# A change to a kernel

A Trainium2 kernel in Tile. Each change is traced through the code before it is run; then its result is given, and at the end why.

## The inputs

From the reference program:

~~~python
D_MODEL = 2048
BATCH = 1
SEQ = 512
DEPTH = 1
D_MIX = D_MODEL
NSA_WIDTH = D_MIX // 2
NSA_HEAD_DIM = 64
NSA_HEADS = NSA_WIDTH // NSA_HEAD_DIM
NSA_KV_HEADS = 4
NSA_GROUP = NSA_HEADS // NSA_KV_HEADS
NSA_KV_WIDTH = NSA_KV_HEADS * NSA_HEAD_DIM
CMP_BLOCK = 32
CMP_STRIDE = 16
CMP_HIDDEN = 4 * NSA_HEAD_DIM
SEL_BLOCK = 64
SEL_TOP = 8
SEL_BONUS = 1.0e4
WINDOW = 512
Q_BLOCK = 128
HGRN_WIDTH = D_MIX - NSA_WIDTH
HGRN_HEAD_DIM = 128
HGRN_HEADS = HGRN_WIDTH // HGRN_HEAD_DIM
HGRN_CHUNK = 64
EPS = 1e-6
NEG_INF = -1e30
IN_SPLITS = [NSA_WIDTH] + [NSA_KV_WIDTH] * 6 + [3 * NSA_HEADS, NSA_WIDTH] + [HGRN_WIDTH] * 4
D_IN = sum(IN_SPLITS)
kernel_name = "hymba_nsa_hgrn2_layer"
_drawn_inputs = setup_inputs
def setup_inputs(seed: int = 0) -> dict:
    key = jax.random.key(seed)
    ks = jax.random.split(key, 16)
    nrm = lambda k, shape, s: jax.random.normal(k, shape, dtype=jnp.float32) * s
    gain = lambda k, shape: 1.0 + nrm(k, shape, 0.02)
    return {
        "x": nrm(ks[0], (BATCH, SEQ, D_MODEL), 1.0),
        "norm_in": gain(ks[1], (DEPTH, D_MODEL)),
        "w_in": nrm(ks[2], (DEPTH, D_MODEL, D_IN), D_MODEL ** -0.5),
        "cmp_pe_k": nrm(ks[3], (DEPTH, CMP_BLOCK, NSA_HEAD_DIM), 0.1),
        "cmp_w1_k": nrm(ks[4], (DEPTH, CMP_BLOCK * NSA_HEAD_DIM, CMP_HIDDEN), (CMP_BLOCK * NSA_HEAD_DIM) ** -0.5),
        "cmp_w2_k": nrm(ks[5], (DEPTH, CMP_HIDDEN, NSA_HEAD_DIM), CMP_HIDDEN ** -0.5),
        "cmp_pe_v": nrm(ks[6], (DEPTH, CMP_BLOCK, NSA_HEAD_DIM), 0.1),
        "cmp_w1_v": nrm(ks[7], (DEPTH, CMP_BLOCK * NSA_HEAD_DIM, CMP_HIDDEN), (CMP_BLOCK * NSA_HEAD_DIM) ** -0.5),
        "cmp_w2_v": nrm(ks[8], (DEPTH, CMP_HIDDEN, NSA_HEAD_DIM), CMP_HIDDEN ** -0.5),
        "lower_bounds": nrm(ks[9], (DEPTH + 1, HGRN_WIDTH), 0.1),
        "nsa_out_norm": gain(ks[10], (DEPTH, NSA_WIDTH)),
        "hgrn_out_norm": gain(ks[11], (DEPTH, HGRN_WIDTH)),
        "w_out": nrm(ks[12], (DEPTH, D_MIX, D_MODEL), D_MIX ** -0.5),
        "final_norm": gain(ks[13], (D_MODEL,)),
    }
def setup_inputs(seed=0):
    import zlib
    import numpy as np
    out = dict(_drawn_inputs(seed))
    spreads = {}
    factors = {'norm_in': 2.769,
     'cmp_pe_k': 8.0,
     'nsa_out_norm': 32.608,
     'hgrn_out_norm': 31.459,
     'final_norm': 7.692,
     'cmp_pe_v': 4.57}
    for name, (base, spread) in spreads.items():
        noise = np.random.default_rng([zlib.crc32(name.encode()), seed]).standard_normal(out[name].shape)
        drawn = base * np.exp(spread * noise) if base else spread * noise
        out[name] = __import__('jax').numpy.asarray(drawn.astype(out[name].dtype))
    for name, factor in factors.items():
        out[name] = (out[name] * factor).astype(out[name].dtype)
    return out
~~~

## The kernel

This version passes the check below. Parts that the changes do not touch are left out, as marked.

~~~python
from contextlib import ExitStack
import numpy as np
import concourse.bass as bass
import concourse.tile as tile
from concourse import mybir
from concourse._compat import with_exitstack
from concourse.masks import make_identity
FP32 = mybir.dt.float32
F32R = mybir.dt.float32r
I32 = mybir.dt.int32
AF = mybir.ActivationFunctionType
ALU = mybir.AluOpType
AX = mybir.AxisListType
P = 128
S = 512
D = 2048
NT = S // P
NK = D // P
HEADS = 16
GROUPS = 4
DH = 64
HH = 8
EPS = 1e-6
BIG = 1e30
WCOLS = 1024
WBUF = 3
NSLAB = 40
PJ = 4
AHEAD = 2
KWB = 4
EVA = "AD"
C_Q, C_KC, C_VC, C_KS, C_VS, C_KW, C_VW, C_GT, C_ZA = 0, 1024, 1280, 1536, 1792, 2048, 2304, 2560, 2608
C_QH, C_FH, C_IH, C_ZH = 3632, 4656, 5680, 6704
@with_exitstack
def hymba_layer(ctx: ExitStack, tc: tile.TileContext, x, norm_in, w_in, pe_k, w1_k, w2_k,
                pe_v, w1_v, w2_v, lower_bounds, nsa_norm, hgrn_norm, w_out, final_norm, out):
    nc = tc.nc
    x2 = x.rearrange("b t d -> (b t) d")
    out2 = out.rearrange("b t d -> (b t) d")
    w_in2 = w_in.rearrange("l d c -> (l d) c")
    w_out2 = w_out.rearrange("l d c -> (l d) c")
    const = ctx.enter_context(tc.tile_pool(name="const", bufs=1))
    big = ctx.enter_context(tc.tile_pool(name="big", bufs=1))
    slab = ctx.enter_context(tc.tile_pool(name="slab", bufs=NSLAB))
    small = ctx.enter_context(tc.tile_pool(name="small", bufs=2))
    psum = ctx.enter_context(tc.tile_pool(name="psum", bufs=1, space=bass.MemoryType.PSUM))
    cnt = [0, 0]
    def nm(s):
        cnt[0] += 1
        return f"{s}_{cnt[0]}"
    def sl(dt=FP32):
        return slab.tile([P, 512], dt, name=nm("s"), tag="s")
    def b8(tag, dt=FP32):
        return big.tile([P, 2048], dt, name=nm(tag), tag=tag, bufs=1)
    def b4(tag, bufs, dt=FP32):
        return big.tile([P, WCOLS], dt, name=nm(tag), tag=tag, bufs=bufs)
    def pj():
        return psum.tile([P, 512], FP32, name=nm("pj"), tag="pj", bufs=PJ)
    def ps_lp():
        return psum.tile([P, 512], FP32, name=nm("lp"), tag="lp", bufs=2)
    def ps_tp():
        return psum.tile([P, 512], FP32, name=nm("tp"), tag="tp", bufs=1)
    def ps_ot():
        return psum.tile([P, 512], FP32, name=nm("ot"), tag="ot", bufs=1)
    def sm(n, tag, dt=FP32, bufs=2):
        return small.tile([P, n], dt, name=nm(tag), tag=tag, bufs=bufs)
    def run(*gens):
        st = [[g, t, 0.0] for g, t in gens]
        while st:
            e = min(st, key=lambda e: e[2] / e[1])
            try:
                c = next(e[0])
                e[2] = max([o[2] / o[1] for o in st if o is not e]) * e[1] + 1e-6 if c is None else e[2] + c
            except StopIteration:
                st.remove(e)
    def chain(*gens):
        for g in gens:
            yield from g
    ident = const.tile([P, P], FP32, name="ident")
    make_identity(nc, ident)
    def rsqrt(ss, n, inv, tag, bufs=2):
        a = sm(n, tag + "a", bufs=bufs)
        nc.vector.tensor_scalar(a, ss, inv, EPS, ALU.mult, ALU.add)
        yi = sm(n, tag + "i", I32, bufs=bufs)
        nc.vector.tensor_scalar(yi, a.bitcast(I32), 1, None, ALU.logical_shift_right)
        nc.vector.tensor_scalar(yi, yi, -1, 0x5F3759DF, ALU.mult, ALU.add)
        y = yi.bitcast(FP32)
        t = sm(n, tag + "t", bufs=bufs)
        for _ in range(3):
            nc.vector.tensor_tensor(t, y, y, ALU.mult)
            nc.vector.tensor_tensor(t, t, a, ALU.mult)
            nc.vector.tensor_scalar(t, t, -0.5, 1.5, ALU.mult, ALU.add)
            nc.vector.tensor_tensor(y, y, t, ALU.mult)
        return y
    xt = [[sl() for _ in range(4)] for _ in range(NT)]
    gain_row = b8("hh0")[0:1, :]
    nc.scalar.dma_start(out=gain_row, in_=norm_in)
    for t in range(NT):
        for c in range(4):
            nc.sync.dma_start(out=xt[t][c], in_=x2[t * P:(t + 1) * P, c * 512:(c + 1) * 512])
    rows = const.tile([48, P], FP32, name="rows")
    nc.scalar.dma_start(out=rows[0:16, :], in_=lower_bounds.rearrange("l (h d) -> (l h) d", d=P))
    nc.scalar.dma_start(out=rows[16:32, :], in_=pe_k.rearrange("l (u i) d -> (l u) (i d)", i=2))
    nc.scalar.dma_start(out=rows[32:48, :], in_=pe_v.rearrange("l (u i) d -> (l u) (i d)", i=2))
    ones_row = const.tile([1, P], FP32, name="ones_row")
    nc.vector.memset(ones_row, 1.0)
    gain_ps = []
    for c in range(4):
        g = pj()
        nc.tensor.matmul(g, ones_row, gain_row[:, c * 512:(c + 1) * 512], start=True, stop=True)
        gain_ps.append(g)
    hT_hi = [b8(f"hh{q}", F32R).rearrange("p (k t) -> p k t", k=4) for q in range(4)]
    hT_lo = [b8(f"hl{q}", F32R).rearrange("p (k t) -> p k t", k=4) for q in range(4)]
    hT = [[q[k // 4][:, k % 4, :] for k in range(NK)] for q in (hT_hi, hT_lo)]
    def split(src_ps, hi, lo):
        nc.scalar.copy(hi, src_ps)
        nc.vector.tensor_tensor(lo, src_ps, hi.bitcast(FP32), ALU.subtract)
    for t in range(NT):
        ss4 = sm(4, "ss4")
        for c in range(4):
            junk = sl()
            nc.scalar.activation(junk, xt[t][c], AF.Square, accum_out=ss4[:, c:c + 1])
        ss = sm(1, "ss")
        nc.vector.tensor_reduce(ss, ss4, AX.X, ALU.add)
        rstd = rsqrt(ss, 1, 1.0 / D, "rx")
        for c in range(4):
            nc.vector.scalar_tensor_tensor(xt[t][c], xt[t][c], rstd, gain_ps[c], ALU.mult, ALU.mult)
            tps = ps_lp()
            for k in range(4):
                nc.tensor.transpose(tps[:, k * P:(k + 1) * P], xt[t][c][:, k * P:(k + 1) * P], ident)
            split(tps.rearrange("p (k t) -> p k t", k=4),
                  hT_hi[c][:, :, t * P:(t + 1) * P], hT_lo[c][:, :, t * P:(t + 1) * P])
    colp = ps_tp()
    nc.tensor.transpose(colp[:, 0:48], rows, ident[0:48, 0:48])
    col = const.tile([P, 48], FP32, name="col")
    nc.vector.tensor_copy(col, colp[:, 0:48])
    lbt = const.tile([P, 4, 8], FP32, name="lbt")
    l0, l1 = col[:, 0:8], col[:, 8:16]
    mx = lbt[:, 0]
    nc.vector.tensor_tensor(mx, l0, l1, ALU.max)
    nc.vector.tensor_tensor(lbt[:, 1], l0, mx, ALU.subtract)
    nc.vector.tensor_tensor(lbt[:, 2], l1, mx, ALU.subtract)
    nc.scalar.activation(lbt[:, 1:3], lbt[:, 1:3], AF.Exp)
    nc.vector.tensor_tensor(lbt[:, 2], lbt[:, 2], lbt[:, 1], ALU.add)
    nc.vector.reciprocal(lbt[:, 2], lbt[:, 2])
    nc.vector.tensor_tensor(lbt[:, 0], lbt[:, 1], lbt[:, 2], ALU.mult)
    lbB, lbA = lbt[:, 1], lbt[:, 3]
    nc.vector.tensor_scalar(lbB, lbt[:, 0], -0.5, 0.5, ALU.mult, ALU.add)
    nc.vector.tensor_scalar(lbA, lbt[:, 0], 0.5, 0.5, ALU.mult, ALU.add)
    dist = const.tile([P, 512], FP32, name="dist")
    nc.gpsimd.iota(dist, pattern=[[-1, 512]], base=384, channel_multiplier=1,
                   allow_small_or_imprecise_dtypes=True)
    mbias = const.tile([P, 512], FP32, name="mbias")
    nc.gpsimd.memset(mbias, 0.0)
    nc.gpsimd.affine_select(out=mbias, in_=mbias, pattern=[[-1, 512]], compare_op=ALU.is_ge,
                            fill=BIG, base=384, channel_multiplier=1)
    distc = const.tile([P, NT, 32], FP32, name="distc")
    nc.gpsimd.iota(distc, pattern=[[P, NT], [-16, 32]], base=-31, channel_multiplier=1,
                   allow_small_or_imprecise_dtypes=True)
    maskc = const.tile([P, NT, 32], FP32, name="maskc")
# ... lines 161 to 163 left out
    keepc = const.tile([P, NT, 32], FP32, name="keepc")
    nc.gpsimd.memset(keepc, 1.0)
    nc.gpsimd.affine_select(out=keepc, in_=keepc, pattern=[[P, NT], [-16, 32]], compare_op=ALU.is_ge,
                            fill=0.0, base=-31, channel_multiplier=1)
    hmf = [sl(), sl()]
    hmask = const.tile([P, 8, 128], I32, name="hmask")
    for m in hmf:
        nc.gpsimd.memset(m, 1.0)
    def window(v, h, step, lo, width):
        nc.gpsimd.affine_select(out=v, in_=v, pattern=[[0, 2], [-step, P // step], [0, h]], compare_op=ALU.is_ge,
                                fill=0.0, base=-lo, channel_multiplier=1)
        nc.gpsimd.affine_select(out=v, in_=v, pattern=[[0, 2], [step, P // step], [0, h]], compare_op=ALU.is_ge,
                                fill=0.0, base=lo + width - 1, channel_multiplier=-1)
    for mi, (h, step, lo, width) in enumerate([(1, 2, 0, 1), (2, 4, 0, 2), (4, 8, 2, 2), (4, 8, 0, 2),
                                               (8, 16, 0, 8), (16, 32, 8, 8), (16, 32, 0, 8)]):
        v = hmf[mi // 4][:, (mi % 4) * P:(mi % 4 + 1) * P]
        window(v.rearrange("p (j b h) -> p j b h", j=2, h=h), h, step, lo, width)
    for i in range(2):
        nc.vector.tensor_copy(hmask[:, 4 * i:4 * i + 4, :].rearrange("p a b -> p (a b)"), hmf[i])
    def load_w(src, k0, kt, c0, c, wt=None):
        raw = b4("raw", WBUF)[:, 0:kt * c].rearrange("p (k c) -> p k c", k=kt)
        nc.sync.dma_start(out=raw, in_=src[k0 * P:(k0 + kt) * P, c0:c0 + c].rearrange("(k p) c -> p k c", p=P))
        if wt is None:
            wt = (b4("whi", WBUF, F32R), b4("wlo", WBUF, F32R))
        hi, lo = [w[:, 0:kt * c].rearrange("p (k c) -> p k c", k=kt) for w in wt]
        nc.scalar.copy(hi, raw)
        nc.vector.tensor_tensor(lo, raw, hi.bitcast(FP32), ALU.subtract)
        return hi, lo
    def proj_fm(acc, c0, c):
        n = c // P
        kt = min(8, WCOLS // c)
        acc += [pj() for _ in range(n)]
        mm = 0.215 * 3
        for k0 in range(0, NK, kt):
            hi, lo = load_w(w_in2, k0, kt, c0, c)
            for j in range(n):
                for k in range(kt):
                    kk = k0 + k
                    hh, hl = hT[0][kk], hT[1][kk]
                    wh, wl = hi[:, k, j * P:(j + 1) * P], lo[:, k, j * P:(j + 1) * P]
                    nc.tensor.matmul(acc[j], wh, hh, start=kk == 0, stop=False)
                    nc.tensor.matmul(acc[j], wh, hl, start=False, stop=False)
                    nc.tensor.matmul(acc[j], wl, hh, start=False, stop=kk == NK - 1)
                    if k % 4 == 3 or k == kt - 1:
                        yield mm * (k % 4 + 1)
    def proj_tm(acc, src, aT, c0, c, done=None):
        kt = WCOLS // c
        while NK % kt:
            kt -= 1
        acc += [pj() for _ in range(NT)]
        mm = 0.215 * 3 * c / 512
        for k0 in range(0, NK, kt):
            hi, lo = load_w(src, k0, kt, c0, c)
            for t in range(NT):
                o = acc[t][:, 0:c]
                for k in range(kt):
                    kk = k0 + k
                    ah, al = aT[0][kk][:, t * P:(t + 1) * P], aT[1][kk][:, t * P:(t + 1) * P]
                    nc.tensor.matmul(o, ah, hi[:, k, :], start=kk == 0, stop=False)
                    nc.tensor.matmul(o, al, hi[:, k, :], start=False, stop=False)
                    nc.tensor.matmul(o, ah, lo[:, k, :], start=False, stop=kk == NK - 1)
                if done is not None and k0 + kt == NK:
                    done(t, acc[t])
                yield mm * kt
    def fm_time(c):
        return NK * 0.215 * 3 * c / P
    kc_hi = const.tile([P, P], F32R, name="kc_hi")
    kc_lo = const.tile([P, P], F32R, name="kc_lo")
    vc_bd = [sl() for _ in range(2)]
    for v in vc_bd:
        nc.gpsimd.memset(v, 0.0)
    def blocks(acc, pcol):
        kv = []
        for j in range(2):
            f = sl()
            nc.scalar.copy(f, acc[j])
            e, o = sl(), sl()
            nc.sync.dma_start(out=e[0:64, :], in_=f[0:64, :])
            nc.sync.dma_start(out=e[64:128, 0:511], in_=f[0:64, 1:512])
            nc.sync.dma_start(out=o[0:64, :], in_=f[64:128, :])
            nc.sync.dma_start(out=o[64:128, 0:511], in_=f[64:128, 1:512])
            kv += [e, o]
        blk = [sl() for _ in range(4)]
        for uq in range(4):
            b4_ = blk[uq].rearrange("p (u g n) -> p u g n", u=4, g=4)
            nc.gpsimd.memset(b4_[:, :, :, 31:32], 0.0)
            pe = col[:, pcol + uq * 4:pcol + uq * 4 + 4].unsqueeze(2).broadcast_to([P, 4, 31])
            for g in range(4):
                src = kv[g].rearrange("p (n u two) -> p u n two", u=8, two=2)
                n0 = uq // 2
                sv = src[:, (uq % 2) * 4:(uq % 2) * 4 + 4, n0:n0 + 31, 0]
                nc.vector.tensor_tensor(b4_[:, :, g, 0:31], sv, pe, ALU.add)
        return blk
    def compress(blk, w1, w2, is_k):
        w1h = []
        for u0 in range(0, 16, 4):
            w = b4("raw", WBUF).rearrange("p (u c) -> p u c", u=4)
            nc.sync.dma_start(out=w, in_=w1[0, u0 * P:(u0 + 4) * P, :].rearrange("(u p) c -> p u c", p=P))
            w1h.append(w)
            if u0 == 0:
                w2t = small.tile([P, 2, DH], FP32, name=nm("w2t"), tag="w2t", bufs=2)
                nc.sync.dma_start(out=w2t, in_=w2[0].rearrange("(f p) d -> p f d", p=P))
                h1p = [ps_lp(), ps_lp()]
            for u in range(u0, u0 + 4):
                for hf in range(2):
                    nc.tensor.matmul(h1p[hf][:, 0:P], w[:, u % 4, hf * P:(hf + 1) * P],
                                     blk[u // 4][:, (u % 4) * P:(u % 4 + 1) * P], start=u == 0, stop=u == 15)
            yield 1.7
        h1 = sl()
        a, b = h1[:, 0:256], h1[:, 256:512]
        for hf in range(2):
            nc.scalar.copy(a[:, hf * P:(hf + 1) * P], h1p[hf][:, 0:P])
        nc.vector.tensor_tensor(b, a, a, ALU.mult)
        nc.vector.tensor_scalar(b, b, 0.044715, 1.0, ALU.mult, ALU.add)
        nc.vector.tensor_tensor(b, b, a, ALU.mult)
        nc.scalar.activation(b, b, AF.Tanh, scale=float(np.sqrt(2.0 / np.pi)))
        nc.vector.scalar_tensor_tensor(b, b, 1.0, a, ALU.add, ALU.mult)
        yield 1.0
        cp = ps_tp()
        if is_k:
            for hf in range(2):
                nc.tensor.matmul(cp[0:64, 0:P], w2t[:, hf, :], b[:, hf * P:(hf + 1) * P],
                                 start=hf == 0, stop=hf == 1)
            nc.scalar.mul(kc_hi[0:64, :], cp[0:64, 0:P], 0.5)
            nc.vector.scalar_tensor_tensor(kc_lo[0:64, :], cp[0:64, 0:P], 0.5, kc_hi[0:64, :].bitcast(FP32),
                                           ALU.mult, ALU.subtract)
            for k in (kc_hi, kc_lo):
                nc.sync.dma_start(out=k[64:128, :].bitcast(FP32), in_=k[0:64, :].bitcast(FP32))
        else:
            for hf in range(2):
                nc.tensor.matmul(cp[:, 0:DH], b[:, hf * P:(hf + 1) * P], w2t[:, hf, :],
                                 start=hf == 0, stop=hf == 1)
            vc = small.tile([P, DH], FP32, name="vc", tag="vc", bufs=1)
            nc.scalar.mul(vc, cp[:, 0:DH], 0.5)
            for g in range(4):
                dst = vc_bd[g // 2][:, (g % 2) * 256:(g % 2 + 1) * 256]
                for r in range(4):
                    nc.sync.dma_start(out=dst[r * 32:(r + 1) * 32, r * DH:(r + 1) * DH],
                                      in_=vc[g * 32:(g + 1) * 32, :])
        yield 0.5
    def split_dma(acc_ps, scale, dsts):
        hi, lo = sl(F32R), sl(F32R)
        if scale == 1.0:
            nc.scalar.copy(hi, acc_ps)
            nc.vector.tensor_tensor(lo, acc_ps, hi.bitcast(FP32), ALU.subtract)
        else:
            nc.scalar.mul(hi, acc_ps, scale)
            nc.vector.scalar_tensor_tensor(lo, acc_ps, scale, hi.bitcast(FP32), ALU.mult, ALU.subtract)
        for dst, half_, part, half in dsts:
            src = (hi, lo)[part]
            nc.sync.dma_start(out=dst[half_ * 64:half_ * 64 + 64, :].bitcast(FP32),
                              in_=src[half * 64:half * 64 + 64, :].bitcast(FP32))
    kd = [[None, None] for _ in range(GROUPS)]
    q2 = [None] * HEADS
    def make_kd(g2, b):
        acc = []
        yield from proj_fm(acc, (C_KS, C_KW)[b] + g2 * P, P)
        if b == 0:
            t = [sl(F32R) for _ in range(4)]
            v = t
        else:
            t = [small.tile([P, 544], F32R, name=nm("kw"), tag="kw", bufs=KWB) for _ in range(4)]
            v = [a[:, 32:544] for a in t]
            for i in range(4):
                g = 2 * g2 + i // 2
                src = (kc_hi, kc_lo)[i % 2]
                nc.gpsimd.tensor_copy(t[i][:, 0:32], src[:, g * 32:(g + 1) * 32].bitcast(FP32))
        split_dma(acc[0], 1.0, [(v[0], 0, 0, 0), (v[0], 1, 0, 0), (v[1], 0, 1, 0), (v[1], 1, 1, 0),
                                (v[2], 0, 0, 1), (v[2], 1, 0, 1), (v[3], 0, 1, 1), (v[3], 1, 1, 1)])
        kd[2 * g2][b], kd[2 * g2 + 1][b] = t[0:2], t[2:4]
    def make_q(p):
        acc = []
        yield from proj_fm(acc, C_Q + p * P, P)
        qe, qo = sl(F32R), sl(F32R)
        split_dma(acc[0], -DH ** -0.5, [(qe, 0, 0, 0), (qe, 1, 1, 0), (qo, 0, 0, 1), (qo, 1, 1, 1)])
        q2[2 * p], q2[2 * p + 1] = qe, qo
    v_tok = [sl() for _ in range(NT)]
    gates = const.tile([P, NT, 48], FP32, name="gates")
    def vs_done(t, acc):
        nc.scalar.copy(v_tok[t][:, 0:256], acc[:, 0:256])
    def vw_done(t, acc):
        nc.scalar.copy(v_tok[t][:, 256:512], acc[:, 0:256])
        nc.scalar.activation(gates[:, t, :], acc[:, 256:304], AF.Tanh, scale=0.5)
        nc.vector.tensor_scalar(gates[:, t, :], gates[:, t, :], 0.5, 0.5, ALU.mult, ALU.add)
    o_nsa = [None] * 8
    ycs = {}
    def slope(h):
        return float(np.float32(2.0 ** (-8.0 * (h + 1) / 16)))
    def head_setup(h):
        g, r = h // 4, h % 4
        if h % 2 == 0:
            o_nsa[h // 2] = sl()
        if r == 0:
            ycs[g] = sl()
        yv = ycs[g].rearrange("p (i r n) -> p i r n", i=4, r=4)[:, :, r, :]
        nc.gpsimd.tensor_scalar(yv, distc, slope(h), None, ALU.mult)
        nc.gpsimd.tensor_tensor(yv, yv, maskc, ALU.add)
        bias = sl()
        nc.vector.scalar_tensor_tensor(bias, dist, slope(h), mbias, ALU.mult, ALU.add)
        return {"h": h, "yv": yv, "bias": bias, "ls": sm(8, "ls", bufs=3), "pt": [[None] * 3 for _ in range(2)]}
    def scores(e, i, b):
        h, yv = e["h"], e["yv"]
# ... lines 366 to 392 left out
        tps = ps_tp()
# ... lines 394 to 408 left out
        for dst, src in parts:
# ... lines 410 to 446 left out
    def attention():
        units = [(h, i, b) for h in range(HEADS) for i in range(NT) for b in range(2)]
        es, ys_, late = {}, {}, []
        def step(gen):
            return next(gen, None)
        for u in range(len(units) + AHEAD):
            if u < len(units):
                h, i, b = units[u]
                while q2[h] is None or kd[h // 4][b] is None:
                    yield None
                if h not in es:
                    es[h] = head_setup(h)
                ys_[u] = scores(es[h], i, b)
                yield (0.24, 0.24, 0.33, 0.44)[i]
            v = u - AHEAD
            if v >= 0:
                h, i, b = units[v]
                flip(es[h], i, b, ys_.pop(v))
                yield 0.11 * (i + 1)
                if late:
                    c = next(late[0], None)
                    if c is None:
                        late.pop(0)
                    else:
                        yield c
                if b == 1 and i % 2 == 1:
                    weigh(es[h], i)
                    yield 0.7 * i
                    if i == 3:
                        late.append(head_out(es.pop(h)))
                        if h % 4 == 3:
                            late.append(attn_cmp(h // 4))
        for g in late:
            yield from g
# ... lines 481 to 487 left out
        nc.scalar.activation(yc, yc, AF.Exp, scale=-1.0)
# ... lines 489 to 498 left out
        tps = ps_tp()
# ... lines 500 to 515 left out
    o_h = [None] * HH
    def hgrn_head(hh, x0, f, vt):
        k, qp = sl(), sl()
        nc.vector.tensor_scalar(f, f, lbB[:, hh:hh + 1], lbA[:, hh:hh + 1], ALU.mult, ALU.add)
        nc.vector.tensor_scalar(k, f, -1.0, 1.0, ALU.mult, ALU.add)
        for jp in range(2):
# ... lines 522 to 527 left out
        def tot():
            nb = 512 // lv["h"]
            return lv["t"][:, lv["off"]:lv["off"] + nb].rearrange("p (b two) -> p b two", two=2)
        def halves(a, h, side):
            return a.rearrange("p (b two h) -> p b two h", two=2, h=h)[:, :, side, :]
        def right2(a, jp, h):
            return a[:, jp * 256:(jp + 1) * 256].rearrange("p (j b two h) -> p j b two h",
                                                           j=2, two=2, h=h)[:, :, :, 1, :]
        def bc(col_, h):
            return col_.unsqueeze(2).broadcast_to([P, 256 // h, h])
        def up_q():
            h = lv["h"]
            v = halves(qp, h, 1)
            nc.vector.tensor_tensor(v, v, bc(tot()[:, :, 0], h), ALU.mult)
        def up_k():
            h = lv["h"]
            v = halves(k, h, 0)
            nc.vector.tensor_tensor(v, v, bc(tot()[:, :, 1], h), ALU.mult)
        def up_t():
            h = lv["h"]
            tv = tot()
            nb = 512 // h
            off = 0 if h == 1 else lv["off"] + nb
            nc.vector.tensor_tensor(tt[:, off:off + nb // 2], tv[:, :, 0], tv[:, :, 1], ALU.mult)
            lv.update(t=tt, off=off, h=2 * h)
# ... lines 553 to 569 left out
        for jp in range(2):
# ... lines 571 to 634 left out
        def att(j, i):
            if i == j:
                return dg[:, j * P:(j + 1) * P]
            if j == 0:
                return sa[:, (i - 1) * P:i * P]
            if j == 1:
                return sb[:, (i - 2) * P:(i - 1) * P]
            return sa[:, 384:512]
        for i in range(NT):
            for j in range(i + 1):
                nc.tensor.matmul(op[:, i * P:(i + 1) * P], att(j, i), vt[j // 2][:, (j % 2) * 256 + (hh % 2) * P:
                                                                               (j % 2) * 256 + (hh % 2) * P + P],
                                 start=j == 0, stop=j == i)
        o = sl()
        nc.scalar.copy(o, op)
        o_h[hh] = o
        yield 2.2
    hq, hf_, hv = {}, {}, {}
    def hgrn_proj(c):
        v2 = [sl(), sl()]
        hv[c] = v2
        def done(t, acc):
            nc.scalar.copy(v2[t // 2][:, (t % 2) * 256:(t % 2 + 1) * 256], acc[:, 0:256])
        yield from proj_tm([], w_in2, hT, C_IH + c * 256, 256, done)
        hq[c], hf_[c] = [], []
        acc = []
        yield from proj_fm(acc, C_QH + c * 256, 256)
        for a in range(2):
            x0 = [sl()[:, 0:384].rearrange("p (j c) -> p j c", j=2) for _ in range(2)]
            for jp in range(2):
                nc.scalar.copy(x0[jp][:, :, 0:P], acc[a][:, jp * 256:(jp + 1) * 256].rearrange("p (j t) -> p j t", j=2))
            hq[c].append(x0)
        acc = []
        yield from proj_fm(acc, C_FH + c * 256, 256)
        for a in range(2):
            f = sl()
            nc.scalar.activation(f, acc[a], AF.Tanh, scale=0.5)
            hf_[c].append(f)
    mT = [[], []]
    def gate_chunk(zc, o_list, nh, gain, g0, sz):
        gb = sl()
        nc.sync.dma_start(out=gb, in_=gain[0:1, g0:g0 + 512].partition_broadcast(P))
        nh4 = 4 * nh
        ss = sm(4 * nh4, "oss")
        for a, o in enumerate(o_list):
            sq = sl()
            nc.scalar.activation(sq, o, AF.Square)
            nc.vector.tensor_reduce(ss[:, a * nh4:(a + 1) * nh4], sq.rearrange("p (a d) -> p a d", a=nh4),
                                    AX.X, ALU.add)
        rstd = rsqrt(ss, 4 * nh4, nh / P, "ro")
        yield 1.0
        for a, o in enumerate(o_list):
            ov = o.rearrange("p (a d) -> p a d", a=nh4)
            nc.vector.tensor_tensor(ov, ov, rstd[:, a * nh4:(a + 1) * nh4].unsqueeze(2).broadcast_to([P, nh4, P // nh]),
                                    ALU.mult)
            ow = o.rearrange("p (i d) -> p i d", i=4)
            nc.gpsimd.tensor_tensor(ow, ow, gb[:, a * P:(a + 1) * P].unsqueeze(1).broadcast_to([P, 4, P]), ALU.mult)
            yield 1.0
        if zc < 2:
            m = [[sl(F32R) for _ in range(4)] for _ in range(2)]
        else:
            m = [[t[:, k * 512:(k + 1) * 512] for k in range(4)]
                 for t in (b8(f"hh{zc - 2}", F32R), b8(f"hl{zc - 2}", F32R))]
        mT[0].extend(m[0])
        mT[1].extend(m[1])
        for t in range(NT):
            for a, o in enumerate(o_list):
                ow = o[:, t * P:(t + 1) * P]
                nc.vector.scalar_tensor_tensor(ow, ow, 0.5, sz[t][:, a * P:(a + 1) * P], ALU.mult, ALU.mult)
            yield 1.0
        for a, o in enumerate(o_list):
            tps = ps_tp()
            for i in range(NT):
                nc.tensor.transpose(tps[:, i * P:(i + 1) * P], o[:, i * P:(i + 1) * P], ident)
            split(tps, m[0][a], m[1][a])
            yield 1.0
    def z_proj(c0, sz):
        def done(t, acc):
            th = sl()
            nc.scalar.activation(th, acc, AF.Tanh, scale=0.5)
            nc.vector.scalar_tensor_tensor(th, th, 1.0, acc, ALU.add, ALU.mult)
            sz.append(th)
        yield from proj_tm([], w_in2, hT, c0, 512, done)
    KC, VC = [], []
    run((proj_tm([], w_in2, hT, C_VS, 256, vs_done), 1))
    run((proj_tm([], w_in2, hT, C_VW, 304, vw_done), 1))
    run((proj_fm(KC, C_KC, 256), 1))
    kblk = blocks(KC, 16)
    run((proj_fm(VC, C_VC, 256), 21), (compress(kblk, w1_k, w2_k, True), 10))
    vblk = blocks(VC, 32)
    run((chain(make_kd(0, 0), make_kd(0, 1), make_q(0)), 31), (compress(vblk, w1_v, w2_v, False), 10))
    fill = [make_q(1), make_q(2), make_kd(1, 0), make_q(3), make_kd(1, 1)] + [make_q(p) for p in range(4, 8)]
    run((attention(), 145), (chain(*fill, hgrn_proj(0)), 156))
    sz = [[] for _ in range(4)]
    for c in range(4):
        heads = chain(*[hgrn_head(2 * c + a, hq[c][a], hf_[c][a], hv[c]) for a in range(2)])
        if c < 3:
            run((heads, 19), (hgrn_proj(c + 1), 62))
        else:
            run((heads, 19), (z_proj(C_ZA, sz[0]), 41))
    run((z_proj(C_ZA + 512, sz[1]), 41), (gate_chunk(0, o_nsa[0:4], 2, nsa_norm, 0, sz[0]), 20))
    run((z_proj(C_ZH, sz[2]), 41), (gate_chunk(1, o_nsa[4:8], 2, nsa_norm, 512, sz[1]), 20))
    run((z_proj(C_ZH + 512, sz[3]), 41), (gate_chunk(2, o_h[0:4], 1, hgrn_norm, 0, sz[2]), 20))
    run((gate_chunk(3, o_h[4:8], 1, hgrn_norm, 512, sz[3]), 1))
    ys = [[None] * 4 for _ in range(NT)]
    yss = const.tile([P, NT, 4], FP32, name="yss")
    def out_done(c):
        def done(t, acc):
            y = sl()
            nc.sync.dma_start(out=y, in_=x2[t * P:(t + 1) * P, c * 512:(c + 1) * 512])
            nc.vector.tensor_tensor(y, y, acc, ALU.add)
            junk = sl()
            nc.scalar.activation(junk, y, AF.Square, accum_out=yss[:, t, c:c + 1])
            ys[t][c] = y
        return done
    for c in range(4):
        run((proj_tm([], w_out2, mT, c * 512, 512, out_done(c)), 1))
    fns = []
    for c in range(4):
        f = sl()
        nc.sync.dma_start(out=f, in_=final_norm.unsqueeze(0)[:, c * 512:(c + 1) * 512].partition_broadcast(P))
        fns.append(f)
    for t in range(NT):
        ss = sm(1, "ss")
        nc.vector.tensor_reduce(ss, yss[:, t, :], AX.X, ALU.add)
        rstd = rsqrt(ss, 1, 1.0 / D, "rx")
        for c in range(4):
            y = ys[t][c]
            nc.vector.scalar_tensor_tensor(y, y, rstd, fns[c], ALU.mult, ALU.mult)
            nc.sync.dma_start(out=out2[t * P:(t + 1) * P, c * 512:(c + 1) * 512], in_=y)
_INS = ["x", "norm_in", "w_in", "cmp_pe_k", "cmp_w1_k", "cmp_w2_k", "cmp_pe_v", "cmp_w1_v", "cmp_w2_v",
        "lower_bounds", "nsa_out_norm", "hgrn_out_norm", "w_out", "final_norm"]
_OUTS = [((1, S, D), "float32")]
def kernel(**inputs):
    import concourse.bacc as _bacc
    from concourse.bass_utils import run_bass_kernel_spmd as _run
    nc = _bacc.Bacc("TRN2", target_bir_lowering=False, num_devices=1)
    arrays, args = {}, []
    for name in _INS:
        a = np.ascontiguousarray(inputs[name])
        arrays[f"in_{name}_dram"] = a
        args.append(nc.dram_tensor(f"in_{name}_dram", a.shape, mybir.dt.from_np(a.dtype), kind="ExternalInput").ap())
    for i, (shape, dtype) in enumerate(_OUTS):
        dt = mybir.dt.from_np(np.dtype(dtype))
        args.append(nc.dram_tensor(f"out_{i}_dram", shape, dt, kind="ExternalOutput").ap())
    with tile.TileContext(nc) as tc:
        hymba_layer(tc, *args)
    r = _run(nc, [arrays], core_ids=[0])
    return r.results[0]["out_0_dram"]
~~~

## The check

Each version is built for the chip and then run in the instruction-level simulator with its race detector on. The run must end, and the outputs must be finite and agree with the reference within bounds. A version can fail by a data race, a semaphore race, a deadlock, NaN or inf, wrong values, a read of memory that it has not written, or a refusal by the build. The simulator fills memory that was never written with NaN and refuses most reads of bytes that still belong to an earlier tile. Tile gives a tile its slot at its first write; tiles of one tag take their slots in the order in which the code first writes them, while other ready work may be reordered; a deadlock over slots is found when the kernel is built.

## Change 1, to the kernel above

~~~diff
--- before.py
+++ after.py
@@ -23,8 +23,8 @@
 EPS = 1e-6
 BIG = 1e30
 WCOLS = 1024
-WBUF = 3
-NSLAB = 40
+WBUF = 10
+NSLAB = 38
 PJ = 4
 AHEAD = 2
 KWB = 4
@@ -92,50 +92,61 @@
             nc.vector.tensor_scalar(t, t, -0.5, 1.5, ALU.mult, ALU.add)
             nc.vector.tensor_tensor(y, y, t, ALU.mult)
         return y
-    xt = [[sl() for _ in range(4)] for _ in range(NT)]
-    gain_row = b8("hh0")[0:1, :]
-    nc.scalar.dma_start(out=gain_row, in_=norm_in)
-    for t in range(NT):
-        for c in range(4):
+    rows = const.tile([64, P], FP32, name="rows")
+    nc.scalar.dma_start(out=rows[0:16, :], in_=norm_in.rearrange("l (k d) -> (l k) d", d=P))
+    nc.scalar.dma_start(out=rows[16:32, :], in_=lower_bounds.rearrange("l (h d) -> (l h) d", d=P))
+    nc.scalar.dma_start(out=rows[32:48, :], in_=pe_k.rearrange("l (u i) d -> (l u) (i d)", i=2))
+    nc.scalar.dma_start(out=rows[48:64, :], in_=pe_v.rearrange("l (u i) d -> (l u) (i d)", i=2))
+    def load_raw(src, k0, kt, c0, c):
+        raw = b4("w", WBUF)[:, 0:kt * c].rearrange("p (k c) -> p k c", k=kt)
+        nc.sync.dma_start(out=raw, in_=src[k0 * P:(k0 + kt) * P, c0:c0 + c].rearrange("(k p) c -> p k c", p=P))
+        return raw
+    xt = [[None] * 4 for _ in range(NT)]
+    first_w = []
+    for c in range(4):
+        for t in range(NT):
+            xt[t][c] = sl()
             nc.sync.dma_start(out=xt[t][c], in_=x2[t * P:(t + 1) * P, c * 512:(c + 1) * 512])
-    rows = const.tile([48, P], FP32, name="rows")
-    nc.scalar.dma_start(out=rows[0:16, :], in_=lower_bounds.rearrange("l (h d) -> (l h) d", d=P))
-    nc.scalar.dma_start(out=rows[16:32, :], in_=pe_k.rearrange("l (u i) d -> (l u) (i d)", i=2))
-    nc.scalar.dma_start(out=rows[32:48, :], in_=pe_v.rearrange("l (u i) d -> (l u) (i d)", i=2))
-    ones_row = const.tile([1, P], FP32, name="ones_row")
-    nc.vector.memset(ones_row, 1.0)
-    gain_ps = []
-    for c in range(4):
-        g = pj()
-        nc.tensor.matmul(g, ones_row, gain_row[:, c * 512:(c + 1) * 512], start=True, stop=True)
-        gain_ps.append(g)
-    hT_hi = [b8(f"hh{q}", F32R).rearrange("p (k t) -> p k t", k=4) for q in range(4)]
-    hT_lo = [b8(f"hl{q}", F32R).rearrange("p (k t) -> p k t", k=4) for q in range(4)]
-    hT = [[q[k // 4][:, k % 4, :] for k in range(NK)] for q in (hT_hi, hT_lo)]
+        first_w.append(load_raw(w_in2, 4 * c, 4, C_KC, 256))
+    colp = ps_tp()
+    nc.tensor.transpose(colp[:, 0:64], rows, ident[0:64, 0:64])
+    col = const.tile([P, 64], FP32, name="col")
+    nc.vector.tensor_copy(col, colp[:, 0:64])
+    hT = [[], []]
+    for q in range(4):
+        for part, tag in enumerate(("hh", "hl")):
+            v = b8(f"{tag}{q}", F32R).rearrange("p (k t) -> p k t", k=4)
+            hT[part] += [v[:, k, :] for k in range(4)]
     def split(src_ps, hi, lo):
         nc.scalar.copy(hi, src_ps)
         nc.vector.tensor_tensor(lo, src_ps, hi.bitcast(FP32), ALU.subtract)
-    for t in range(NT):
-        ss4 = sm(4, "ss4")
-        for c in range(4):
+    def x_quad(c):
+        for k in range(4):
+            kk = 4 * c + k
+            tps = ps_lp()
+            for t in range(NT):
+                nc.tensor.transpose(tps[:, t * P:(t + 1) * P], xt[t][c][:, k * P:(k + 1) * P], ident)
+            g = col[:, kk:kk + 1]
+            nc.scalar.mul(hT[0][kk], tps, g)
+            nc.vector.scalar_tensor_tensor(hT[1][kk], tps, g, hT[0][kk].bitcast(FP32), ALU.mult, ALU.subtract)
+    ss_in = const.tile([P, NT, 4], FP32, name="ss_in")
+    def x_squares(c):
+        for t in range(NT):
             junk = sl()
-            nc.scalar.activation(junk, xt[t][c], AF.Square, accum_out=ss4[:, c:c + 1])
-        ss = sm(1, "ss")
-        nc.vector.tensor_reduce(ss, ss4, AX.X, ALU.add)
-        rstd = rsqrt(ss, 1, 1.0 / D, "rx")
-        for c in range(4):
-            nc.vector.scalar_tensor_tensor(xt[t][c], xt[t][c], rstd, gain_ps[c], ALU.mult, ALU.mult)
-            tps = ps_lp()
-            for k in range(4):
-                nc.tensor.transpose(tps[:, k * P:(k + 1) * P], xt[t][c][:, k * P:(k + 1) * P], ident)
-            split(tps.rearrange("p (k t) -> p k t", k=4),
-                  hT_hi[c][:, :, t * P:(t + 1) * P], hT_lo[c][:, :, t * P:(t + 1) * P])
-    colp = ps_tp()
-    nc.tensor.transpose(colp[:, 0:48], rows, ident[0:48, 0:48])
-    col = const.tile([P, 48], FP32, name="col")
-    nc.vector.tensor_copy(col, colp[:, 0:48])
+            nc.scalar.activation(junk, xt[t][c], AF.Square, accum_out=ss_in[:, t, c:c + 1])
+    rs = const.tile([P, 2, NT], FP32, name="rs")
+    rs_bc = const.tile([P, 512], FP32, name="rs_bc")
+    def x_norm():
+        ss = sm(NT, "ss")
+        nc.vector.tensor_reduce(ss, ss_in, AX.X, ALU.add)
+        nc.vector.tensor_copy(rs[:, 0, :], rsqrt(ss, NT, 1.0 / D, "rx"))
+        nc.vector.tensor_scalar(rs[:, 1, :], rs[:, 0, :], 0.5, None, ALU.mult)
+        bp = ps_tp()
+        for t in range(NT):
+            nc.tensor.transpose(bp[:, t * P:(t + 1) * P], rs[:, 0, t:t + 1].broadcast_to([P, P]), ident)
+        nc.scalar.copy(rs_bc, bp)
     lbt = const.tile([P, 4, 8], FP32, name="lbt")
-    l0, l1 = col[:, 0:8], col[:, 8:16]
+    l0, l1 = col[:, 16:24], col[:, 24:32]
     mx = lbt[:, 0]
     nc.vector.tensor_tensor(mx, l0, l1, ALU.max)
     nc.vector.tensor_tensor(lbt[:, 1], l0, mx, ALU.subtract)
@@ -180,22 +191,24 @@
         window(v.rearrange("p (j b h) -> p j b h", j=2, h=h), h, step, lo, width)
     for i in range(2):
         nc.vector.tensor_copy(hmask[:, 4 * i:4 * i + 4, :].rearrange("p a b -> p (a b)"), hmf[i])
-    def load_w(src, k0, kt, c0, c, wt=None):
-        raw = b4("raw", WBUF)[:, 0:kt * c].rearrange("p (k c) -> p k c", k=kt)
-        nc.sync.dma_start(out=raw, in_=src[k0 * P:(k0 + kt) * P, c0:c0 + c].rearrange("(k p) c -> p k c", p=P))
+    def load_w(src, k0, kt, c0, c, wt=None, raw=None):
+        if raw is None:
+            raw = load_raw(src, k0, kt, c0, c)
         if wt is None:
-            wt = (b4("whi", WBUF, F32R), b4("wlo", WBUF, F32R))
+            wt = (b4("w", WBUF, F32R), b4("w", WBUF, F32R))
         hi, lo = [w[:, 0:kt * c].rearrange("p (k c) -> p k c", k=kt) for w in wt]
         nc.scalar.copy(hi, raw)
         nc.vector.tensor_tensor(lo, raw, hi.bitcast(FP32), ALU.subtract)
         return hi, lo
-    def proj_fm(acc, c0, c):
+    def proj_fm(acc, c0, c, raws=None, before=None):
         n = c // P
         kt = min(8, WCOLS // c)
         acc += [pj() for _ in range(n)]
         mm = 0.215 * 3
         for k0 in range(0, NK, kt):
-            hi, lo = load_w(w_in2, k0, kt, c0, c)
+            if before is not None:
+                before(k0 // kt)
+            hi, lo = load_w(w_in2, k0, kt, c0, c, raw=raws and raws[k0 // kt])
             for j in range(n):
                 for k in range(kt):
                     kk = k0 + k
@@ -236,7 +249,7 @@
         kv = []
         for j in range(2):
             f = sl()
-            nc.scalar.copy(f, acc[j])
+            nc.vector.tensor_tensor(f, acc[j], rs_bc, ALU.mult)
             e, o = sl(), sl()
             nc.sync.dma_start(out=e[0:64, :], in_=f[0:64, :])
             nc.sync.dma_start(out=e[64:128, 0:511], in_=f[0:64, 1:512])
@@ -257,7 +270,7 @@
     def compress(blk, w1, w2, is_k):
         w1h = []
         for u0 in range(0, 16, 4):
-            w = b4("raw", WBUF).rearrange("p (u c) -> p u c", u=4)
+            w = b4("w", WBUF).rearrange("p (u c) -> p u c", u=4)
             nc.sync.dma_start(out=w, in_=w1[0, u0 * P:(u0 + 4) * P, :].rearrange("(u p) c -> p u c", p=P))
             w1h.append(w)
             if u0 == 0:
@@ -302,13 +315,10 @@
                                       in_=vc[g * 32:(g + 1) * 32, :])
         yield 0.5
     def split_dma(acc_ps, scale, dsts):
-        hi, lo = sl(F32R), sl(F32R)
-        if scale == 1.0:
-            nc.scalar.copy(hi, acc_ps)
-            nc.vector.tensor_tensor(lo, acc_ps, hi.bitcast(FP32), ALU.subtract)
-        else:
-            nc.scalar.mul(hi, acc_ps, scale)
-            nc.vector.scalar_tensor_tensor(lo, acc_ps, scale, hi.bitcast(FP32), ALU.mult, ALU.subtract)
+        f, hi, lo = sl(), sl(F32R), sl(F32R)
+        nc.vector.scalar_tensor_tensor(f, acc_ps, scale, rs_bc, ALU.mult, ALU.mult)
+        nc.scalar.copy(hi, f)
+        nc.vector.tensor_tensor(lo, f, hi.bitcast(FP32), ALU.subtract)
         for dst, half_, part, half in dsts:
             src = (hi, lo)[part]
             nc.sync.dma_start(out=dst[half_ * 64:half_ * 64 + 64, :].bitcast(FP32),
@@ -340,10 +350,10 @@
     v_tok = [sl() for _ in range(NT)]
     gates = const.tile([P, NT, 48], FP32, name="gates")
     def vs_done(t, acc):
-        nc.scalar.copy(v_tok[t][:, 0:256], acc[:, 0:256])
+        nc.scalar.mul(v_tok[t][:, 0:256], acc[:, 0:256], rs[:, 0, t:t + 1])
     def vw_done(t, acc):
-        nc.scalar.copy(v_tok[t][:, 256:512], acc[:, 0:256])
-        nc.scalar.activation(gates[:, t, :], acc[:, 256:304], AF.Tanh, scale=0.5)
+        nc.scalar.mul(v_tok[t][:, 256:512], acc[:, 0:256], rs[:, 0, t:t + 1])
+        nc.scalar.activation(gates[:, t, :], acc[:, 256:304], AF.Tanh, scale=rs[:, 1, t:t + 1])
         nc.vector.tensor_scalar(gates[:, t, :], gates[:, t, :], 0.5, 0.5, ALU.mult, ALU.add)
     o_nsa = [None] * 8
     ycs = {}
@@ -654,7 +664,7 @@
         v2 = [sl(), sl()]
         hv[c] = v2
         def done(t, acc):
-            nc.scalar.copy(v2[t // 2][:, (t % 2) * 256:(t % 2 + 1) * 256], acc[:, 0:256])
+            nc.scalar.mul(v2[t // 2][:, (t % 2) * 256:(t % 2 + 1) * 256], acc[:, 0:256], rs[:, 0, t:t + 1])
         yield from proj_tm([], w_in2, hT, C_IH + c * 256, 256, done)
         hq[c], hf_[c] = [], []
         acc = []
@@ -662,13 +672,16 @@
         for a in range(2):
             x0 = [sl()[:, 0:384].rearrange("p (j c) -> p j c", j=2) for _ in range(2)]
             for jp in range(2):
-                nc.scalar.copy(x0[jp][:, :, 0:P], acc[a][:, jp * 256:(jp + 1) * 256].rearrange("p (j t) -> p j t", j=2))
+                cs = slice(jp * 256, (jp + 1) * 256)
+                nc.vector.tensor_tensor(x0[jp][:, :, 0:P], acc[a][:, cs].rearrange("p (j t) -> p j t", j=2),
+                                        rs_bc[:, cs].rearrange("p (j t) -> p j t", j=2), ALU.mult)
             hq[c].append(x0)
         acc = []
         yield from proj_fm(acc, C_FH + c * 256, 256)
         for a in range(2):
             f = sl()
-            nc.scalar.activation(f, acc[a], AF.Tanh, scale=0.5)
+            nc.vector.tensor_tensor(f, acc[a], rs_bc, ALU.mult)
+            nc.scalar.activation(f, f, AF.Tanh, scale=0.5)
             hf_[c].append(f)
     mT = [[], []]
     def gate_chunk(zc, o_list, nh, gain, g0, sz):
@@ -700,7 +713,8 @@
         for t in range(NT):
             for a, o in enumerate(o_list):
                 ow = o[:, t * P:(t + 1) * P]
-                nc.vector.scalar_tensor_tensor(ow, ow, 0.5, sz[t][:, a * P:(a + 1) * P], ALU.mult, ALU.mult)
+                nc.vector.scalar_tensor_tensor(ow, ow, rs[:, 1, t:t + 1], sz[t][:, a * P:(a + 1) * P],
+                                               ALU.mult, ALU.mult)
             yield 1.0
         for a, o in enumerate(o_list):
             tps = ps_tp()
@@ -711,18 +725,20 @@
     def z_proj(c0, sz):
         def done(t, acc):
             th = sl()
-            nc.scalar.activation(th, acc, AF.Tanh, scale=0.5)
+            nc.scalar.activation(th, acc, AF.Tanh, scale=rs[:, 1, t:t + 1])
             nc.vector.scalar_tensor_tensor(th, th, 1.0, acc, ALU.add, ALU.mult)
             sz.append(th)
         yield from proj_tm([], w_in2, hT, c0, 512, done)
     KC, VC = [], []
-    run((proj_tm([], w_in2, hT, C_VS, 256, vs_done), 1))
-    run((proj_tm([], w_in2, hT, C_VW, 304, vw_done), 1))
-    run((proj_fm(KC, C_KC, 256), 1))
-    kblk = blocks(KC, 16)
+    run((proj_fm(KC, C_KC, 256, first_w, x_quad), 1))
+    for c in range(4):
+        x_squares(c)
+    x_norm()
+    kblk = blocks(KC, 32)
     run((proj_fm(VC, C_VC, 256), 21), (compress(kblk, w1_k, w2_k, True), 10))
-    vblk = blocks(VC, 32)
-    run((chain(make_kd(0, 0), make_kd(0, 1), make_q(0)), 31), (compress(vblk, w1_v, w2_v, False), 10))
+    vblk = blocks(VC, 48)
+    run((proj_tm([], w_in2, hT, C_VS, 256, vs_done), 21), (compress(vblk, w1_v, w2_v, False), 10))
+    run((chain(proj_tm([], w_in2, hT, C_VW, 304, vw_done), make_kd(0, 0), make_kd(0, 1), make_q(0)), 1))
     fill = [make_q(1), make_q(2), make_kd(1, 0), make_q(3), make_kd(1, 1)] + [make_q(p) for p in range(4, 8)]
     run((attention(), 145), (chain(*fill, hgrn_proj(0)), 156))
     sz = [[] for _ in range(4)]
@@ -738,6 +754,7 @@
     run((gate_chunk(3, o_h[4:8], 1, hgrn_norm, 512, sz[3]), 1))
     ys = [[None] * 4 for _ in range(NT)]
     yss = const.tile([P, NT, 4], FP32, name="yss")
+    fns = []
     def out_done(c):
         def done(t, acc):
             y = sl()
@@ -745,23 +762,55 @@
             nc.vector.tensor_tensor(y, y, acc, ALU.add)
             junk = sl()
             nc.scalar.activation(junk, y, AF.Square, accum_out=yss[:, t, c:c + 1])
+            (nc.vector if c == 3 else nc.gpsimd).tensor_tensor(y, y, fns[c], ALU.mult)
             ys[t][c] = y
         return done
-    for c in range(4):
-        run((proj_tm([], w_out2, mT, c * 512, 512, out_done(c)), 1))
-    fns = []
-    for c in range(4):
+    def last_weights():
+        res = []
+        for i in range(8):
+            if i < 4:
+                if i % 2 == 0:
+                    pair = b8(f"hh{2 + i // 2}", F32R), b8(f"hl{2 + i // 2}", F32R)
+                wt = [a[:, (i % 2) * 1024:(i % 2 + 1) * 1024] for a in pair]
+            else:
+                wt = None
+            res.append(load_w(w_out2, 2 * i, 2, 1536, 512, wt))
+            yield 1.0
+        last_w.extend(res)
+    def last_chunk():
+        for t in range(NT):
+            acc = pj()
+            for k in range(NK):
+                ah, al = mT[0][k][:, t * P:(t + 1) * P], mT[1][k][:, t * P:(t + 1) * P]
+                hi, lo = [w[:, k % 2, :] for w in last_w[k // 2]]
+                nc.tensor.matmul(acc, ah, hi, start=k == 0, stop=False)
+                nc.tensor.matmul(acc, al, hi, start=False, stop=False)
+                nc.tensor.matmul(acc, ah, lo, start=False, stop=k == NK - 1)
+            out_done(3)(t, acc)
+            ss = sm(1, "yt")
+            nc.vector.tensor_reduce(ss, yss[:, t, :], AX.X, ALU.add)
+            rstd = rsqrt(ss, 1, 1.0 / D, "ry")
+            for c in range(4):
+                y = ys[t][c]
+                if c % 2:
+                    nc.vector.tensor_scalar(y, y, rstd, None, ALU.mult)
+                else:
+                    nc.scalar.mul(y, y, rstd)
+                nc.sync.dma_start(out=out2[t * P:(t + 1) * P, c * 512:(c + 1) * 512], in_=y)
+    last_w = []
+    for c in range(3):
         f = sl()
         nc.sync.dma_start(out=f, in_=final_norm.unsqueeze(0)[:, c * 512:(c + 1) * 512].partition_broadcast(P))
         fns.append(f)
-    for t in range(NT):
-        ss = sm(1, "ss")
-        nc.vector.tensor_reduce(ss, yss[:, t, :], AX.X, ALU.add)
-        rstd = rsqrt(ss, 1, 1.0 / D, "rx")
-        for c in range(4):
-            y = ys[t][c]
-            nc.vector.scalar_tensor_tensor(y, y, rstd, fns[c], ALU.mult, ALU.mult)
-            nc.sync.dma_start(out=out2[t * P:(t + 1) * P, c * 512:(c + 1) * 512], in_=y)
+        p = proj_tm([], w_out2, mT, c * 512, 512, out_done(c))
+        if c < 2:
+            run((p, 1))
+        else:
+            f = sl()
+            nc.sync.dma_start(out=f, in_=final_norm.unsqueeze(0)[:, 1536:2048].partition_broadcast(P))
+            fns.append(f)
+            run((p, 41), (last_weights(), 10))
+    last_chunk()
 _INS = ["x", "norm_in", "w_in", "cmp_pe_k", "cmp_w1_k", "cmp_w2_k", "cmp_pe_v", "cmp_w1_v", "cmp_w2_v",
         "lower_bounds", "nsa_out_norm", "hgrn_out_norm", "w_out", "final_norm"]
 _OUTS = [((1, S, D), "float32")]
~~~

### Trace

1. The hunks in order.
   - Constants: `WBUF` goes 3 to 10, `NSLAB` 40 to 38.
   - Prologue: `rows` and `col` grow to 64. `load_raw` uses a shared tag "w". `first_w` holds four raw tiles. `x_quad`, `x_squares` and `x_norm` replace the normalisation loop, with new `ss_in`, `rs` and `rs_bc`; `gain_ps` goes.
   - `load_w`: raw, hi and lo all take tag "w". `proj_fm` gains `raws` and `before`.
   - `blocks`, `split_dma`, `vs_done`, `vw_done`, `hgrn_proj`, `gate_chunk`, `z_proj`: rescaled by `rs` or `rs_bc`. `compress` loads into "w".
   - Schedule: KC first, then VC, VS, VW.
   - Tail: `fns` loaded early, `last_weights` run beside chunk 2, `last_chunk` does chunk 3 token tile by token tile.
   Left out in part or whole: attn_cmp, flip, head_out, hgrn_head, hymba_layer, mm192, scores, weigh.

2. Space, in KiB per partition. `big` is 8 x 8 = 64 for hh/hl plus 10 x 4 = 40 for "w"; slab is 38 x 2 = 76; "kw" is 4 x 2176 B = 8.5. That is 188.5 KiB, or 193024 B. The printed const tiles: ident 512, rows 512, col 256, lbt 128, dist 2048, mbias 2048, distc, maskc and keepc 1536, hmask 4096, kc pair 1024, gates 768, ss_in 64, rs 32, rs_bc 2048, yss 64, which is 15136 B. Small tiles: w2t 1024, vc 256 and about 1.6 KiB of statistics on the printed lines. The sum is about 211.1 kB against the roughly 208 KiB (212992 B) that the Trainium skill's SBUF page gives as usable. It fits on the printed lines; left-out tiles cannot be added.

3. Prologue. Does `x_quad(c)` read what is written? `xt[t][c]` is loaded for every t in the c loop, `col[:, 0:16]` holds the gain rows, and `hT[0][kk]` is written over all 512 columns before `hT[1][kk]` reads it. `before(k0 // kt)` with c=256 has kt=4, so calls 0..3 write kk 0..15 just ahead of the matmuls that use them. Bounds 16:24, 24:32 and pcol 32, 48 agree with the new row order. `hh0` is no longer also `gain_row`. This holds.

4. Scaling by rstd. The projections are linear in x, so scaling after is equal. `rs_bc` is the transpose of `rs[:, 0, t]` broadcast over columns: out[m, n] = rs[n], token along the free axis, as the feature-major users need. `x_norm` is written before `blocks` reads `rs_bc`. The KC matmuls read the unscaled hT, and `blocks` multiplies. `z_proj` forms (tanh(rs·acc/2)+1)·acc, and `gate_chunk` supplies the missing rs/2 through `rs[:, 1, t:t+1]`. Token tile t sits on the partitions of `ow`. The values agree. In `scalar_tensor_tensor(f, acc_ps, scale, rs_bc, ...)` only one input is PSUM, which the PSUM page of the Trainium skill allows.

5. Slots of "w" at the start. `first_w` holds 4 and each `load_w(..., raw=...)` adds 2. With 10 slots a pass has 4+2=6, then fewer raws; no blockage. `compress` beside `proj_fm` holds short-lived tiles: each w is released after its own matmuls. No cycle shows.

6. Slab at the tail. mT from zc 0 and 1 holds 16, `ys` 16, `fns` 4: 36, plus one `junk`, within 38. zc 2 and 3 keep mT in hh0, hl0, hh1, hl1, so `last_weights` taking hh2, hl2, hh3, hl3 destroys only hT quads 2 and 3, whose last readers are the z_proj matmuls. That closes.

7. Slots of "w" during `run((p, 41), (last_weights(), 10))`. `load_w(w_out2, 2 * i, 2, 1536, 512, wt)` for i=0..3 passes `wt`, so only raw takes "w". For i=4..7 `wt = None`, so hi and lo take two "w" slots each and stay live until `last_chunk` reads `last_w`. That is 8 of 10 slots. Does `p` still load after that point? `proj_tm` with c=512 has kt=2: eight loads, four yields each of 0.215·3·2 = 1.29, or 0.03146 per yield after division by 41. Each `last_weights` yield adds 0.1.

8. Running `run` by hand. The lowest ratio goes next, p first on the tie. p yield 1 reaches 0.031; lw i=0 reaches 0.1. p yields 2 to 4 reach 0.126; i=1 reaches 0.2. p to yield 7 (0.220); i=2. p to 10 (0.315); i=3. p to 13 (0.409); i=4, the first to keep two slots, reaches 0.5. p to 16 (0.503); i=5. p to 20 (0.629), p's load 4 at yield 17; i=6. p to 23 (0.724), load 5 at yield 21; i=7 reaches 0.8. Then p yields 24 (0.755), 25 (0.787) and 26 (0.818); yield 25 begins p's load 6, at k0=12. Load 7 begins at yield 29.

9. Does i=7 itself fit? Held: 6 from i=4..6, and p's load 5 hi and lo. raw and hi make 10; lo waits for load 5's pair, freed by the matmuls through yield 24, which need nothing from i=7. It proceeds.

10. Does load 6 fit? Held: 8 slots, hi and lo of i=4..7. `raw` takes slot 9 and `hi` slot 10. `nc.vector.tensor_tensor(lo, raw, hi.bitcast(FP32), ...)` writes lo while it reads raw and hi, so raw cannot be released before lo is written, and lo needs an eleventh slot. hi waits for load 6's matmuls, which also need lo.

11. Could one of the eight be released? Their readers are the matmuls of `last_chunk`. The first `acc = pj()` there needs one of PJ=4 PSUM slots. p's four accumulators hold all four until `done(t, acc[t])`, which runs only when k0+kt == 16, after loads 6 and 7. So last_chunk waits on p, p's load 6 waits on a "w" slot, and that slot waits on last_chunk. The cycle closes for every order, because tiles of one tag are first written in code order and lo of load 6 follows all eight.

12. Remaining: the `fns` multiply on `nc.gpsimd` touches SBUF only, and `rs` scalars are fp32 [P,1]. No earlier fault shows.

13. Weighing. The values, operands and printed space hold. The slot cycle in tag "w" at load 6 of chunk 2 needs 8+3=11 slots of 10 and follows from fixed generator counts. The forecast is a deadlock found when the kernel is built.

Verdict before the run: it deadlocks (chance of passing: 4 in 100).

### Result

The version deadlocked.

~~~text
DeadlockException: Deadlock detected!
Tile pj_1789_9687 (needed by I-9688, InstMatmult from kernel.py::786) is waiting for a slot of tag 'pj' of pool 'psum' (bufs=4); all of that tag's slots are held by pj_1733_9375, pj_1734_9376, pj_1735_9377, pj_1736_9378.
Tile w_1777_9606 (needed by I-9608, InstTensorTensor from kernel.py::201) is waiting for a slot of tag 'w' of pool 'big' (bufs=10); all of that tag's slots are held by w_1758_9503, w_1759_9504, w_1761_9527, w_1762_9528, w_1767_9563, w_1768_9564, w_1773_9593, w_1774_9594, w_1775_9603, w_1776_9605.
If the tiles on a line above must be live at the same time, raise bufs= for their tag or give some of them another tag.
  line 829, in kernel: with tile.TileContext(nc) as tc:
~~~

## Trying a fix

Steps 10 and 11 found it: `w_1777` is load 6's lo, `w_1775` and `w_1776` its raw and hi, the other eight holders the parked pairs, and `pj_1789` is `last_chunk`'s first accumulator. A repair must put `p`'s last loads before the fourth parked pair.

~~~diff
--- before.py
+++ after.py
@@ -810,5 +810,5 @@
             nc.sync.dma_start(out=f, in_=final_norm.unsqueeze(0)[:, 1536:2048].partition_broadcast(P))
             fns.append(f)
-            run((p, 41), (last_weights(), 10))
+            run((p, 41), (last_weights(), 7))
     last_chunk()
 _INS = ["x", "norm_in", "w_in", "cmp_pe_k", "cmp_w1_k", "cmp_w2_k", "cmp_pe_v", "cmp_w1_v", "cmp_w2_v",
~~~

With rate 7, i=6 comes at ratio 0.857 and i=7 at 1.0. Load 6 of `p` starts at 0.755 over four parked slots, load 7 at 0.881 over six, so their peaks without older pairs are 7 and 9 of 10. The older pairs leave through `p`'s own matmuls. i=7 follows `p`'s yield 32 and needs nine. Space and the slab's 37 of 38 stay unchanged; a numeric fault hidden by the deadlock remains the risk. Chance of passing: 87 in 100.

The patched version passed the check.

The pass confirms that keeping `p`'s loads ahead of the fourth parked pair ends the deadlock, though the patched version was not run on a chip. It cures the fault for the check and gives up writing the i=7 pair beside `p`'s last loads. "A repair must put" is too strong: an eleventh slot also breaks the cycle, if space allows. The order rests on tuned rates; running the last pair after `p` would fix it outright.

## Why change 1 failed

A tile keeps its slot until its last reader is done, and tiles of one tag are first written in code order; the check's notes give the order of first writes, and the slot holders that the message lists fit the rest. Tiles pinned for a later stage therefore have to leave room for each full load that the running stage writes after them, whenever their reader waits for that stage. Before the change, "raw", "whi" and "wlo" were separate tags, and no weights were kept from one projection to the next.

On a chip. The build stops while the instructions are being ordered, so no program exists and nothing reaches a chip.

The trace in hindsight. Steps 7, 8, 10 and 11 decided it and hold: eight pinned slots, p's load 6 after i=7, lo as the eleventh slot, and `pj` closing the cycle. Step 2 could not add left-out tiles, and steps 3 and 4 could not see the left-out readers. The patched version keeps those hunks, so its pass shows that the whole fits and that its values agree within the check, without testing any hunk alone.

To carry over. When a change preloads tiles for a later stage from a tag that a running stage still draws on, count, at each load of the running stage, the slots pinned before it plus that full load (raw, hi and lo together) against `bufs`, and check whether the pinned tiles' reader itself waits for the running stage, as here through its PSUM slots.
